# A change to a kernel

A Trainium2 kernel in Tile. Each change is traced through the code before it is run; then its result is given, and at the end why.

## The inputs

From the reference program:

~~~python
D_MODEL = 1024
BATCH = 1
SEQ = 512
DEPTH = 2
HEAD_DIM = 64
CONV_CH = 256
CONV_K = 31
SC_CH = 256
SC_K = 3
SWA_Q_HEADS = 4
SWA_KV_HEADS = 2
WINDOW = 128
BLOCK = 128
FOX_HEADS = 4
N_BUCKETS = 32
MAX_DISTANCE = 128
D_FF = 2816
N_BRANCH = 4
EPS = 1e-6
NEG_INF = -1e30
SWA_COLS = (SWA_Q_HEADS + 2 * SWA_KV_HEADS) * HEAD_DIM
FOX_COLS = 3 * FOX_HEADS * HEAD_DIM + FOX_HEADS
_SIZES = (CONV_CH, CONV_CH,
          SC_CH, SC_CH, SC_CH,
          SWA_Q_HEADS * HEAD_DIM, SWA_KV_HEADS * HEAD_DIM, SWA_KV_HEADS * HEAD_DIM,
          FOX_HEADS * HEAD_DIM, FOX_HEADS * HEAD_DIM, FOX_HEADS * HEAD_DIM, FOX_HEADS,
          N_BRANCH * D_MODEL)
SPLITS = tuple(int(s) for s in np.cumsum(_SIZES)[:-1])
IN_COLS = int(sum(_SIZES))
kernel_name = "hybrid_gated_conformer_shortconv_swa_fox"
_drawn_inputs = setup_inputs
def setup_inputs(seed: int = 0) -> dict:
    key = jax.random.key(seed)
    ks = jax.random.split(key, 32)
    L, D = DEPTH, D_MODEL
    return {
        "x": _normal(ks[0], (BATCH, SEQ, D), 1.0),
        "rel_bias": _normal(ks[1], (N_BUCKETS, SWA_Q_HEADS), 0.5),
        "ffn1_norm": 1.0 + _normal(ks[2], (L, D), 0.05),
        "ffn1_w_gate": _normal(ks[3], (L, D, D_FF), D ** -0.5),
        "ffn1_w_up": _normal(ks[4], (L, D, D_FF), D ** -0.5),
        "ffn1_w_down": _normal(ks[5], (L, D_FF, D), D_FF ** -0.5),
        "mix_norm": 1.0 + _normal(ks[6], (L, D), 0.05),
        "w_in": _normal(ks[7], (L, D, IN_COLS), D ** -0.5),
        "b_forget": 3.0 + _normal(ks[8], (L, FOX_HEADS), 0.5),
        "conf_dw": _normal(ks[9], (L, CONV_K, CONV_CH), CONV_K ** -0.5),
        "conf_dw_b": _normal(ks[10], (L, CONV_CH), 0.02),
        "conf_ln_g": 1.0 + _normal(ks[11], (L, CONV_CH), 0.05),
        "conf_ln_b": _normal(ks[12], (L, CONV_CH), 0.02),
        "conf_w_out": _normal(ks[13], (L, CONV_CH, D), CONV_CH ** -0.5),
        "sc_conv": _normal(ks[14], (L, SC_K, SC_CH), SC_K ** -0.5),
        "sc_w_out": _normal(ks[15], (L, SC_CH, D), SC_CH ** -0.5),
        "swa_q_norm": 1.0 + _normal(ks[16], (L, HEAD_DIM), 0.05),
        "swa_k_norm": 1.0 + _normal(ks[17], (L, HEAD_DIM), 0.05),
        "swa_sink": _normal(ks[18], (L, SWA_Q_HEADS), 0.5),
        "swa_w_o": _normal(ks[19], (L, SWA_Q_HEADS * HEAD_DIM, D), (SWA_Q_HEADS * HEAD_DIM) ** -0.5),
        "fox_q_norm": 1.0 + _normal(ks[20], (L, HEAD_DIM), 0.05),
        "fox_k_norm": 1.0 + _normal(ks[21], (L, HEAD_DIM), 0.05),
        "fox_w_o": _normal(ks[22], (L, FOX_HEADS * HEAD_DIM, D), (FOX_HEADS * HEAD_DIM) ** -0.5),
        "w_out": _normal(ks[23], (L, D, D), D ** -0.5),
        "ffn2_norm": 1.0 + _normal(ks[24], (L, D), 0.05),
        "ffn2_w_gate": _normal(ks[25], (L, D, D_FF), D ** -0.5),
        "ffn2_w_up": _normal(ks[26], (L, D, D_FF), D ** -0.5),
        "ffn2_w_down": _normal(ks[27], (L, D_FF, D), D_FF ** -0.5),
    }
def setup_inputs(seed=0):
    import zlib
    import numpy as np
    out = dict(_drawn_inputs(seed))
    spreads = {}
    factors = {'conf_dw_b': 3.4,
     'conf_ln_b': 7.088,
     'swa_q_norm': 8.0,
     'swa_k_norm': 8.0,
     'swa_sink': 29.626,
     'fox_q_norm': 6.609,
     'fox_k_norm': 5.872}
    for name, (base, spread) in spreads.items():
        noise = np.random.default_rng([zlib.crc32(name.encode()), seed]).standard_normal(out[name].shape)
        drawn = base * np.exp(spread * noise) if base else spread * noise
        out[name] = __import__('jax').numpy.asarray(drawn.astype(out[name].dtype))
    for name, factor in factors.items():
        out[name] = (out[name] * factor).astype(out[name].dtype)
    return out
~~~

## The kernel

This version passes the check below. Parts that the changes do not touch are left out, as marked.

~~~python
from collections import deque
from contextlib import ExitStack
import numpy as np
import concourse.bass as bass
from concourse import mybir
F32 = mybir.dt.float32
F32R = mybir.dt.float32r
BF16 = mybir.dt.bfloat16
AF = mybir.ActivationFunctionType
ALU = mybir.AluOpType
AX = mybir.AxisListType
P = 128
S = 512
NB = 4
D = 1024
KD = 8
FF = 2816
NF = 22
HALVES = ((0, 12), (12, 22))
EPS = 1e-6
NEG = -1e30
O_N1, O_NM, O_N2 = 0, 8, 16
O_DW = 24
O_DWB = O_DW + 62
O_LNG = O_DWB + 2
O_LNB = O_LNG + 2
O_SC = O_LNB + 2
O_AQ = O_SC + 6
O_AK, O_FQ, O_FK = O_AQ + 1, O_AQ + 2, O_AQ + 3
O_SK = O_AK + 3
O_BF = O_SK + 4
# ... lines 32 to 46 stand in the diff
    sb = ctx.enter_context(tc.tile_pool(name="sb", bufs=1))
    psp = ctx.enter_context(tc.tile_pool(name="ps", bufs=1, space=bass.MemoryType.PSUM))
    uid = [0]
    def T(shape, dt, tag, bufs=1):
        uid[0] += 1
        return sb.tile(shape, dt, tag=tag, bufs=bufs, name=f"{tag}_{uid[0]}")
    def PSM():
        uid[0] += 1
        return psp.tile([P, S], F32, tag="mm", bufs=6, name=f"mm_{uid[0]}")
    def PSB():
        uid[0] += 1
        return psp.tile([P, S], F32, tag="bg", bufs=2, name=f"bg_{uid[0]}")
    def TP():
        return T([P, S], F32, "tp", 5)
    def SM(n):
        return T([P, n], F32, f"sm{n}", 6)
    def LT(i, dt=F32R):
        return T([P, S], dt, f"L{i}")
    def f(ap):
        return ap.bitcast(F32)
    V, A = nc.vector, nc.scalar
    mm = nc.tensor.matmul
    def stt(o, i0, s, i1, a, b):
        V.scalar_tensor_tensor(out=o, in0=i0, scalar=s, in1=i1, op0=a, op1=b)
    def ts(o, i0, s1, s2, a, b=None):
        if b is None:
            V.tensor_scalar(out=o, in0=i0, scalar1=s1, scalar2=None, op0=a)
        else:
            V.tensor_scalar(out=o, in0=i0, scalar1=s1, scalar2=s2, op0=a, op1=b)
# ... lines 76 to 87 stand in the diff
    def cm(i):
        return ct[:, C_M + i:C_M + i + 1]
    def pc(l, o, n=1):
        return pt_[:, l * NPAR + o:l * NPAR + o + n]
    nchunk = wst.shape[0]
# ... lines 93 to 100 stand in the diff
            sched.append(("w", ci))
            ci += 1
        for kc in range(4):
            sched.append(("v", l * 4 + kc))
        for _ in range(n_mix_tail + per_ffn):
            sched.append(("w", ci))
            ci += 1
    assert ci == nchunk
    loaded = deque()
# ... lines 110 to 117 stand in the diff
        src = wst[i] if kind == "w" else wv[i]
        st = T([P, n], F32, "ws", 2)
# ... lines 120 to 128 stand in the diff
        return loaded.popleft()
    def kt(w, c=P):
        return [t.rearrange("p (k c) -> p k c", c=c) for t in w]
    def mm3(ps, w, xx, first, last):
        mm(ps, lhsT=w[0], rhs=xx[0], start=first, stop=False)
        mm(ps, lhsT=w[0], rhs=xx[1], start=False, stop=False)
        mm(ps, lhsT=w[1], rhs=xx[0], start=False, stop=last)
# ... lines 136 to 164 stand in the diff
        else:
# ... lines 166 to 178 stand in the diff
    def proj2(st, wa, pa, wb, pb):
        for k in range(KD):
            for w, ps in ((wa, pa), (wb, pb)):
                mm3(ps, (w[0][:, k, :], w[1][:, k, :]), st.x[k], k == 0, k == KD - 1)
    def down(hs, mg, nk, after):
        pss = [PSM() for _ in range(4)]
        for kc in range(nk):
            w = kt(nextw(), S)
            for c in range(4):
                for kk in range(2):
                    mm3(pss[c], (w[0][:, kk, c * P:(c + 1) * P], w[1][:, kk, c * P:(c + 1) * P]),
# ... lines 190 to 196 stand in the diff
                wg, wu = kt(nextw()), kt(nextw())
# ... lines 198 to 203 stand in the diff
                gs, us = TP(), TP()
                V.tensor_mul(gs, pg, st.rb)
                A.activation(gs, gs, AF.Silu)
                V.tensor_mul(us, pu, st.rb)
                V.tensor_mul(us, us, gs)
                i = 2 * (t - t0)
                h, hl = LT(i), LT(i + 1)
                split(h, hl, us)
                hs.append((h, hl))
            last = hi_ == 1
# ... lines 214 to 224 stand in the diff
    def setup():
        V.tensor_copy(idb, ident)
        V.tensor_copy(cmb, ct[:, C_CM:C_CM + P])
        rt = T([32, 4], F32, "rt")
        nc.gpsimd.dma_start(rt, relb)
        oh = TP()
        nc.gpsimd.dma_start(oh[0:32, 0:384], cst[0:32, C_OH:C_OH + 384])
        ng = TP()
        nc.gpsimd.dma_start(ng[0:4, 0:384], cst[0:4, C_NEG:C_NEG + 384])
        ps = PSB()
        mm(ps[0:4, 0:384], lhsT=rt, rhs=oh[0:32, 0:384], start=True, stop=True)
        br = TP()
        V.tensor_add(br[0:4, 0:384], ps[0:4, 0:384], ng[0:4, 0:384])
        scr = tc.dram_tile([4, P * 385], F32, name="toep")
        dst = bass.AP(tensor=scr.tensor, offset=scr.offset, ap=[[P * 385, 4], [385, P], [1, 384]])
        nc.gpsimd.dma_start(dst, br[0:4, 0:384].rearrange("p (o c) -> p o c", o=1).to_broadcast([4, P, 384]))
# ... lines 241 to 247 stand in the diff
                q.popleft()()
                n -= 1
        cacc = [None, None]
        uu = [None, None]
        def conv_taps(c, j0, j1):
            def go():
                if cacc[c] is None:
                    cacc[c] = T([P, S], F32, f"cacc{c}")
                for j in range(j0, j1):
# ... lines 257 to 263 stand in the diff
        def glu(c, pa, pb):
            sg, ca = TP(), TP()
            V.tensor_mul(sg, pb, rb)
            A.activation(sg, sg, AF.Sigmoid)
            V.tensor_mul(ca, pa, rb)
            u = T([P, 30 + S], F32, f"u{c}")
# ... lines 270 to 277 stand in the diff
            def mean():
                s["a"] = TP()
                V.tensor_add(s["a"], cacc[0], cacc[1])
                ps = PSB()
                mm(ps, lhsT=ones, rhs=s["a"], start=True, stop=True)
                for c in range(2):
                    stt(cacc[c], ps, -4.0, cacc[c], ALU.mult, ALU.add)
            def var():
                q0, q1 = TP(), TP()
                A.activation(q0, cacc[0], AF.Square, scale=2.0)
                A.activation(q1, cacc[1], AF.Square, scale=2.0)
                V.tensor_add(q0, q0, q1)
# ... lines 290 to 296 stand in the diff
                    V.tensor_mul(y, cacc[c], s["r"])
                    ts(y, y, pc(l, O_LNG + c), pc(l, O_LNB + c), ALU.mult, ALU.add)
                    A.activation(sg, y, AF.Sigmoid)
                    V.tensor_mul(y, y, sg)
                    hi, lo = LT(20 + 2 * c), LT(21 + 2 * c)
                    split(hi, lo, y)
# ... lines 303 to 364 stand in the diff
            ab, e, w, t = SM(16), SM(16), SM(16), SM(16)
            ts(ab, z, -1.0, None, ALU.mult)
            V.tensor_tensor(out=ab, in0=ab, in1=z, op=ALU.min)
            A.activation(e, ab, AF.Exp)
            ts(w, e, 1.0, None, ALU.add)
            A.activation(t, w, AF.Ln)
            stt(e, w, -1.0, e, ALU.add, ALU.subtract)
            V.reciprocal(w, w)
            V.tensor_mul(e, e, w)
            V.tensor_sub(t, t, e)
            stt(t, z, 0.0, t, ALU.min, ALU.subtract)
            lg = T([P, NB, 4, 32], F32, "L25")
            V.memset(lg, 0.0)
            t3 = t.rearrange("p (j h o) -> p j h o", j=NB, o=1)
            for c in range(4):
                ts(lg[:, :, :, c:c + 1], t3, 1.0 if c < 2 else -1.0, None, ALU.mult)
            ps = PSB()
            for j in range(NB):
                mm(ps[:, j * P:], lhsT=lg[:, j].rearrange("p h c -> p (h c)"), rhs=tri[:, 0:S - j * P],
                   start=j == 0, stop=j == NB - 1)
            hi, lo = LT(24), TP()
            A.copy(hi, ps)
            V.tensor_sub(lo, ps, f(hi))
            for o, m in ((bq, 0), (bk, 3)):
                t = TP()
                ts(t, lo, cm(m + 1), cm(m + 2), ALU.mult, ALU.add)
                stt(o, f(hi), cm(m), t, ALU.mult, ALU.add)
        fo = [(None, None), (None, None)]
        ptile = {}
        def fox_unit(h, i):
            def go():
                t, r = h // 2, slice(64 * (h % 2), 64 * (h % 2) + 64)
                if i == 0:
                    ptile["h"] = T([P, 2048], F32R, "pth").rearrange("p (q j c) -> p q j c", q=4, j=4)
                    ptile["l"] = T([P, 2048], F32R, "ptl").rearrange("p (q j c) -> p q j c", q=4, j=4)
                    V.memset(f(ptile["h"][:, 2, 3, :]), 0.0)
                    V.memset(f(ptile["l"][:, 2, 3, :]), 0.0)
                W = (i + 1) * P
                N = max(W, 256)
                qs_, hb = slice(i * P, (i + 1) * P), slice(32 * h, 32 * h + 4)
                ps = PSB()
                (qh, ql), (kh, kl) = fq[t], fk[t]
                mm(ps[:, 0:N], lhsT=qh[r, qs_], rhs=kh[r, 0:N], start=True, stop=False)
                mm(ps[:, qs_], lhsT=idb, rhs=cmb, start=False, stop=False)
                mm(ps[:, 0:N], lhsT=qh[r, qs_], rhs=kl[r, 0:N], start=False, stop=False)
                mm(ps[:, 0:N], lhsT=ql[r, qs_], rhs=kh[r, 0:N], start=False, stop=False)
                mm(ps[:, 0:N], lhsT=bq[hb, qs_], rhs=bk[hb, 0:N], start=False, stop=True,
                   tile_position=(32 * h, 0))
                nm, sm = SM(1), SM(1)
                V.tensor_reduce(nm, ps[:, 0:W], AX.X, ALU.max, negate=True)
                p = TP()
                A.activation(p[:, 0:W], ps[:, 0:W], AF.Exp, bias=nm, accum_out=sm)
                V.reciprocal(sm, sm)
                ts(p[:, 0:W], p[:, 0:W], sm, None, ALU.mult)
                pT = PSB()
                for j in range(i + 1):
                    nc.tensor.transpose(pT[:, j * P:(j + 1) * P], p[:, j * P:(j + 1) * P], ident)
                split(ptile["h"][:, i, 0:i + 1, :].rearrange("p j c -> p (j c)"),
                      ptile["l"][:, i, 0:i + 1, :].rearrange("p j c -> p (j c)"), pT[:, 0:W])
            return go
        def fox_out(h):
            def go():
                t, r = h // 2, slice(64 * (h % 2), 64 * (h % 2) + 64)
                if h % 2 == 0:
                    fo[t] = (LT(16 + 2 * t), LT(17 + 2 * t))
                ps = PSB()
                for j in range(NB):
                    q0 = min(j, 2)
                    v0, v1 = (z[:, j, P + t * P:P + (t + 1) * P] for z in (vh, vl))
                    p0, p1 = ptile["h"][:, q0:, j, :], ptile["l"][:, q0:, j, :]
                    o = ps[:, q0 * P:]
                    mm(o, lhsT=v0, rhs=p0, start=j == 0, stop=False)
                    mm(o, lhsT=v0, rhs=p1, start=False, stop=False)
                    mm(o, lhsT=v1, rhs=p0, start=False, stop=j == NB - 1)
                split(fo[t][0][r, :], fo[t][1][r, :], ps[r, :])
            return go
        aq, ak = [], [None]
        so = [(None, None), (None, None)]
        stile = {}
        def swa_unit(pr, n):
            def go():
                if n == 0:
                    stile["h"] = T([P, 2048], F32R, "pth").rearrange("p (h s c) -> p h s c", h=2, s=8)
                    stile["l"] = T([P, 2048], F32R, "ptl").rearrange("p (h s c) -> p h s c", h=2, s=8)
# ... lines 449 to 452 left out
                qs_ = slice(n * P, (n + 1) * P)
                c0 = max(n - 1, 0) * P
                (qh, ql), (kh, kl) = aq[pr], ak[0]
                s = TP().rearrange("p (h k) -> p h k", h=2)
                for hf in range(2):
                    r = slice(64 * hf, 64 * hf + 64)
                    ps = PSB()
                    mm3(ps[:, 0:256], (qh[r, qs_], ql[r, qs_]), (kh[r, c0:c0 + 256], kl[r, c0:c0 + 256]),
                        True, True)
                    V.tensor_add(s[:, hf, 0:W], ps[:, 0:W], bias[:, 2 * pr + hf, 256 - W:256])
                mx, es, sm = SM(2), SM(2), SM(2)
                sk = pc(l, O_SK + 2 * pr, 2)
# ... lines 465 to 467 left out
                A.activation(es, es, AF.Exp)
                ts(mx, mx, -1.0, None, ALU.mult)
                for hf in range(2):
                    A.activation(s[:, hf, 0:W], s[:, hf, 0:W], AF.Exp, bias=mx[:, hf:hf + 1],
# ... lines 472 to 474 left out
                pT = PSB()
                for hf in range(2):
                    ts(s[:, hf, 0:W], s[:, hf, 0:W], sm[:, hf:hf + 1], None, ALU.mult)
                    for b in range(nb):
                        nc.tensor.transpose(pT[:, hf * W + b * P:hf * W + (b + 1) * P],
                                            s[:, hf, b * P:(b + 1) * P], ident)
                sl = (slice(0, 1), slice(1, 3), slice(3, 5), slice(5, 8, 2))[n]
                split(stile["h"][:, :, sl, :], stile["l"][:, :, sl, :],
                      pT[:, 0:2 * W].rearrange("p (h b c) -> p h b c", h=2, b=nb))
            return go
        def swa_out(pr):
            def go():
                so[pr] = (LT(26 + 2 * pr), LT(27 + 2 * pr))
                for hf in range(2):
                    r = slice(64 * hf, 64 * hf + 64)
                    ps = PSB()
                    for n_, j in enumerate((0, 2, 1, 3)):
                        q0 = min(j, 2) * P
                        v0, v1 = vh[:, j, 0:P], vl[:, j, 0:P]
                        p0 = stile["h"][:, hf, 2 * j:2 * j + 2, :]
                        p1 = stile["l"][:, hf, 2 * j:2 * j + 2, :]
                        o = ps[:, q0:q0 + 256]
                        mm(o, lhsT=v0, rhs=p0, start=n_ == 0, stop=False, skip_group_check=True)
                        mm(o, lhsT=v0, rhs=p1, start=False, stop=False, skip_group_check=True)
# ... lines 499 to 551 stand in the diff
        def branch(ops, kind, work):
            for mg in range(2):
                wo = kt(nextw(), S)
                for c in range(4):
                    d = 4 * mg + c
                    w, pg, pp = kt(nextw()), PSM(), PSM()
                    proj(st, w, pg)
                    for kk in range(2):
                        mm3(pp, (wo[0][:, kk, c * P:(c + 1) * P], wo[1][:, kk, c * P:(c + 1) * P]),
                            ops[kk], kk == 0, kk == 1)
                    sg = TP()
                    V.tensor_mul(sg, pg, rb)
                    A.activation(sg, sg, AF.Sigmoid)
                    if kind == 0:
                        mg_[d] = LT(d, F32)
                        V.tensor_mul(mg_[d], pp, sg)
                    else:
                        V.tensor_mul(sg, pp, sg)
                        V.tensor_add(mg_[d], mg_[d], sg)
                    if kind == 3:
                        hi, lo = LT(mslots[d]), LT(mslots[d] + 1)
                        split(hi, lo, mg_[d])
                        mT.append((hi, lo))
# ... lines 575 to 588 stand in the diff
        pump(qf, 99)
# ... lines 590 to 614 stand in the diff
def _buckets():
    d = np.arange(P)
    big = 16 + (np.log(np.maximum(d, 1).astype(np.float32) / np.float32(16))
                / np.float32(np.log(8.0)) * np.float32(16)).astype(np.int32)
    return np.where(d < 16, d, np.minimum(big, 31))
def _constants():
    c = np.zeros((P, NCST), np.float32)
# ... lines 622 to 627 stand in the diff
    c[:, C_CM:C_CM + P] = np.where(p[None] <= p[:, None], 0.0, NEG)
    r = p % 32
# ... lines 630 to 635 stand in the diff
        if 0 <= dist < P:
            c[b[dist], C_OH + e] = 1.0
        else:
            c[:, C_NEG + e] = NEG
    return c
def _tiles_k8(w):
    n = w.shape[1] // P
    return w.reshape(KD, P, n, P).transpose(2, 1, 0, 3).reshape(n, P, 1024)
def _tiles_k2(w):
    kc = w.shape[0] // 256
    return w.reshape(kc, 2, P, 2, S).transpose(3, 0, 2, 1, 4).reshape(2, kc, P, 1024)
def _arrays(i):
    chunks, vals = [], []
    def ffn(l, n):
        g, u = _tiles_k8(i[f"ffn{n}_w_gate"][l]), _tiles_k8(i[f"ffn{n}_w_up"][l])
        d = _tiles_k2(i[f"ffn{n}_w_down"][l])
        for t0, t1 in HALVES:
            for t in range(t0, t1):
                chunks.extend([g[t], u[t]])
            for mg in range(2):
                chunks.extend(d[mg, t0 // 2:t1 // 2])
    par = []
    rep = lambda a: np.broadcast_to(a[None], (P, a.shape[0]))
    col = lambda a: np.tile(a, 2)[:, None]
    for l in range(2):
# ... lines 661 to 670 stand in the diff
        so = i["swa_w_o"][l].reshape(4, 64, D)[[0, 2, 1, 3]].reshape(256, D)
        for b, wo in ((1, i["sc_w_out"][l]), (2, so), (0, i["conf_w_out"][l]), (3, i["fox_w_o"][l])):
            o = _tiles_k2(wo)
            for mg in range(2):
                chunks.append(o[mg, 0])
                chunks.extend(gates[b * 8 + 4 * mg:b * 8 + 4 * mg + 4])
        o = _tiles_k2(i["w_out"][l])
        for mg in range(2):
            chunks.extend(o[mg])
        ffn(l, 2)
        par += [i["ffn1_norm"][l].reshape(KD, P).T, i["mix_norm"][l].reshape(KD, P).T,
                i["ffn2_norm"][l].reshape(KD, P).T]
        par += [i["conf_dw"][l][:, c * P:(c + 1) * P].T for c in range(2)]
        par += [i[n][l].reshape(2, P).T for n in ("conf_dw_b", "conf_ln_g", "conf_ln_b")]
        par += [i["sc_conv"][l][:, c * P:(c + 1) * P].T for c in range(2)]
        par += [col(i[n][l]) for n in ("swa_q_norm", "swa_k_norm", "fox_q_norm", "fox_k_norm")]
        par += [rep(i["swa_sink"][l][[0, 2, 1, 3]]), rep(i["b_forget"][l])]
    return {
        "xin": i["x"][0].T.reshape(KD, P, S).transpose(1, 0, 2),
        "wst": np.stack(chunks),
        "wv": np.concatenate(vals),
        "par": np.concatenate(par, axis=1),
        "relb": i["rel_bias"][:, [0, 2, 1, 3]],
        "cst": _constants(),
    }
def kernel(**inputs):
# ... lines 697 to 701 left out
    for name, a in _arrays({k: np.asarray(v) for k, v in inputs.items()}).items():
        a = np.ascontiguousarray(a)
        arrays[name] = a
        args.append(nc.dram_tensor(name, a.shape, mybir.dt.from_np(a.dtype), kind="ExternalInput").ap())
    args.append(nc.dram_tensor("out", (P, KD, S), F32, kind="ExternalOutput").ap())
# ... lines 707 to 710 left out
    return np.ascontiguousarray(got.transpose(1, 0, 2).reshape(D, S).T)[None]
~~~

## The check

Each version is built for the chip and then run in the instruction-level simulator with its race detector on. The run must end, and the outputs must be finite and agree with the reference within bounds. A version can fail by a data race, a semaphore race, a deadlock, NaN or inf, wrong values, a read of memory that it has not written, or a refusal by the build. The simulator fills memory that was never written with NaN and refuses most reads of bytes that still belong to an earlier tile. Tile gives a tile its slot at its first write; tiles of one tag take their slots in the order in which the code first writes them, while other ready work may be reordered; a deadlock over slots is found when the kernel is built. The race detector takes semaphore waits and drains, with what follows from them, as order. Queue order serves between TensorE's matmuls and transposes, except in the row-tile case below; on another engine it does not order a compute instruction's write after an earlier compute instruction's read, whatever the distance. It also counts as data races, when nothing orders them, two engines on one PSUM bank and 32-partition quadrant, reads included; two matmuls from different row tiles of one tiling mode into one bank and quadrant; and two Pool instructions in which different Q7 cores both read or both write the same 16 partitions, the cores being counted from each operand's start partition. A wait on an engine's compute instruction covers its earlier compute instructions. Most reads of SBUF or PSUM bytes last written under another tensor's name are refused, padding included.

## Change 1, to the kernel above

~~~diff
--- before.py
+++ after.py
@@ -32,15 +32,19 @@
 NPAR = O_BF + 4
 C_ONE = 0
 C_BD = 128
-C_ID = 256
-C_TRI = 384
-C_CM = 896
-C_M = 1024
-C_EPS = 1030
-C_OH = 1031
+C_BQ = 256
+C_ID = 384
+C_TRI = 512
+C_CM = 1024
+C_M = 1152
+C_EPS = 1158
+C_EPS64 = 1159
+C_OH = 1160
 C_NEG = C_OH + 384
 NCST = C_NEG + 384
 SWA_PAIRS = ((0, 2), (1, 3))
+ZORDER = ("ca0", "cb0", "ca1", "cb1", "aq0", "sc0", "aq1", "sx0", "ak", "sb0", "V",
+          "fq0", "sc1", "fq1", "sx1", "fk0", "sb1", "fk1")
 def _trunk(tc, xin, wst, wv, par, relb, cst, out):
     nc = tc.nc
     ctx = ExitStack()
@@ -76,12 +80,11 @@
     x = [T([P, S], F32, f"x{k}") for k in range(KD)]
     pt_ = T([P, 2 * NPAR], F32, "par")
     ct = T([P, C_OH], F32, "cst")
-    A.dma_start(pt_, par)
-    for k in range(KD):
-        A.dma_start(x[k], xin[:, k, :])
-    nc.gpsimd.dma_start(ct, cst[:, 0:C_OH])
+    nc.sync.dma_start(pt_, par)
+    eps64 = ct[:, C_EPS64:C_EPS64 + 1]
     ones = ct[:, C_ONE:C_ONE + P]
     bd = ct[:, C_BD:C_BD + P]
+    bq1 = ct[:, C_BQ:C_BQ + P]
     ident = ct[:, C_ID:C_ID + P]
     tri = ct[:, C_TRI:C_TRI + S]
     eps = ct[:, C_EPS:C_EPS + 1]
@@ -93,8 +96,8 @@
     sched = []
     ci = 0
     per_ffn = 2 * NF + 2 * (NF // 2)
-    n_mix_head = 8
-    n_mix_tail = 9 + 4 * (2 + 8) + 8
+    n_mix_head = ZORDER.index("V")
+    n_mix_tail = len(ZORDER) - 1 - n_mix_head + 4 * (2 + 8) + 8
     for l in range(2):
         n1 = per_ffn + n_mix_head
         for _ in range(n1):
@@ -110,8 +113,6 @@
     pos = [0]
     AHEAD = 2
     def load_one():
-        if pos[0] >= len(sched):
-            return
         kind, i = sched[pos[0]]
         pos[0] += 1
         n = 1024 if kind == "w" else 776
@@ -120,9 +121,29 @@
         wh = T([P, n], F32R, "wh", 3)
         wl = T([P, n], F32R, "wl", 3)
         nc.sync.dma_start(st, src)
-        A.copy(wh, st)
-        V.tensor_sub(wl, st, f(wh))
+        split(wh, wl, st)
         loaded.append((wh, wl))
+    def load_first():
+        ts_ = []
+        for i in range(2):
+            pos[0] += 1
+            ts_.append((T([P, 1024], F32, "ws", 2), T([P, 1024], F32R, "wh", 3), T([P, 1024], F32R, "wl", 3)))
+        nc.sync.dma_start(x[0], xin[:, 0, :])
+        for h in range(2):
+            sl = slice(512 * h, 512 * h + 512)
+            for i in range(2):
+                nc.sync.dma_start(ts_[i][0][:, sl], wst[i, :, sl])
+            for k in (1, 2, 3) if h == 0 else (4, 5, 6, 7):
+                nc.sync.dma_start(x[k], xin[:, k, :])
+        nc.sync.dma_start(ct, cst[:, 0:C_OH])
+        norm_split(st, 0)
+        for h in range(2):
+            sl = slice(512 * h, 512 * h + 512)
+            for t in ts_:
+                split(t[1][:, sl], t[2][:, sl], t[0][:, sl])
+            for k in (1, 2, 3) if h == 0 else (4, 5, 6, 7):
+                norm_split(st, k)
+        loaded.extend(t[1:] for t in ts_)
     def nextw():
         while len(loaded) <= AHEAD and pos[0] < len(sched):
             load_one()
@@ -136,29 +157,28 @@
     def split(o_hi, o_lo, src):
         A.copy(o_hi, src)
         V.tensor_sub(o_lo, src, f(o_hi))
-    def newton(r, r0, v, t, vscale=None):
-        stt(t, r0, -0.5, r0, ALU.mult, ALU.mult)
-        stt(t, v, eps, t, ALU.add, ALU.mult)
-        stt(r, t, 1.5, r0, ALU.add, ALU.mult)
-    def rstd(r, v, t, r0):
-        A.activation(r0, v, AF.Ln, bias=eps)
+    def rstd(r, v, r0, e=None):
+        e = eps if e is None else e
+        A.activation(r0, v, AF.Ln, bias=e)
         A.activation(r0, r0, AF.Exp, scale=-0.5)
-        newton(r, r0, v, t)
+        stt(r, r0, -0.5, r0, ALU.mult, ALU.mult)
+        stt(r, v, e, r, ALU.add, ALU.mult)
+        stt(r, r, 1.5, r0, ALU.add, ALU.mult)
     class Norm:
         pass
     def norm_begin(l, off):
         st = Norm()
-        st.l, st.off, st.hi, st.lo = l, off, [], []
+        st.l, st.off, st.x = l, off, []
         st.ss = None
         return st
-    def norm_tile(st, k):
+    def norm_split(st, k):
         g = pc(st.l, st.off + k)
         hi = T([P, S], F32R, f"xh{k}")
         lo = T([P, S], F32R, f"xl{k}")
         A.activation(hi, x[k], AF.Identity, scale=g)
         stt(lo, x[k], g, f(hi), ALU.mult, ALU.subtract)
-        st.hi.append(hi)
-        st.lo.append(lo)
+        st.x.append((hi, lo))
+    def norm_sq(st, k):
         if st.ss is None:
             st.ss = T([P, S], F32, "ss")
             A.activation(st.ss, x[k], AF.Square)
@@ -166,13 +186,13 @@
             sq = TP()
             A.activation(sq, x[k], AF.Square)
             V.tensor_add(st.ss, st.ss, sq)
-    def norm_end(st):
+    def norm_end(st, k0):
+        for k in range(k0, KD):
+            norm_sq(st, k)
         ps = PSB()
         mm(ps, lhsT=ones, rhs=st.ss, start=True, stop=True)
-        rb = T([P, S], F32, "rb")
-        rstd(rb, ps, TP(), TP())
-        st.rb = rb
-        st.x = list(zip(st.hi, st.lo))
+        st.rb = T([P, S], F32, "rb")
+        rstd(st.rb, ps, TP())
     def proj(st, w, ps):
         for k in range(KD):
             mm3(ps, (w[0][:, k, :], w[1][:, k, :]), st.x[k], k == 0, k == KD - 1)
@@ -190,7 +210,7 @@
                         hs[2 * kc + kk], kc == 0 and kk == 0, kc == nk - 1 and kk == 1)
                 if kc == nk - 1:
                     after(4 * mg + c, pss[c])
-    def ffn(st, nxt, fin=None):
+    def ffn(st, nxt, fin=None, mid=True):
         for hi_, (t0, t1) in enumerate(HALVES):
             hs = []
             for t in range(t0, t1):
@@ -198,6 +218,9 @@
                 pg, pu = PSM(), PSM()
                 if t == 0:
                     proj2(st, wg, pg, wu, pu)
+                    norm_end(st, 4 if mid else 0)
+                    if not mid:
+                        setup()
                 else:
                     proj(st, wg, pg)
                     proj(st, wu, pu)
@@ -214,11 +237,14 @@
             def after(d, ps):
                 stt(x[d], ps, 0.5, x[d], ALU.mult, ALU.add)
                 if last and nxt is not None:
-                    norm_tile(nxt, d)
+                    norm_split(nxt, d)
                 if last and fin is not None:
                     fin(d)
             for mg in range(2):
                 down(hs, mg, (t1 - t0) // 2, after)
+                if last and nxt is not None and mg == 0:
+                    for d in range(4):
+                        norm_sq(nxt, d)
     idb = T([P, P], BF16, "idb")
     cmb = T([P, P], BF16, "cmb")
     bias = T([P, 4, 256], F32, "bias")
@@ -241,7 +267,6 @@
         src = bass.AP(tensor=scr.tensor, offset=scr.offset + 127, ap=[[384, P], [P * 385, 4], [1, 256]])
         nc.gpsimd.dma_start(bias, src)
     def mixer(l, st, nxt):
-        rb = st.rb
         qa, qs, qf = deque(), deque(), deque()
         def pump(q, n):
             while n > 0 and q:
@@ -257,7 +282,7 @@
                     w = pc(l, O_DW + c * 31 + j)
                     src = uu[c][:, j:j + S]
                     if j == 0:
-                        ts(cacc[c], src, w, pc(l, O_DWB + c), ALU.mult, ALU.add)
+                        A.activation(cacc[c], src, AF.Identity, bias=pc(l, O_DWB + c), scale=w)
                     else:
                         stt(cacc[c], src, w, cacc[c], ALU.mult, ALU.add)
             return go
@@ -270,8 +295,8 @@
             uu[c] = u
             V.memset(u[:, 0:30], 0.0)
             V.tensor_mul(u[:, 30:30 + S], ca, sg)
-            for j in range(0, 31, 2):
-                qa.append(conv_taps(c, j, min(31, j + 2)))
+            for j in range(31):
+                qa.append(conv_taps(c, j, j + 1))
         confT = []
         def layernorm():
             s = {}
@@ -290,7 +315,7 @@
                 ps = PSB()
                 mm(ps, lhsT=ones, rhs=q0, start=True, stop=True)
                 s["r"] = TP()
-                rstd(s["r"], ps, TP(), TP())
+                rstd(s["r"], ps, TP())
             def act(c):
                 def go():
                     y, sg = TP(), TP()
@@ -303,62 +328,17 @@
                     confT.append((hi, lo))
                 return go
             qa.extend([mean, var, act(0), act(1)])
-        def qknorm(ps, g, scale, li):
+        def qknorm(ps, off, isq, li):
             z, sq = TP(), TP()
             V.tensor_mul(z, ps, rb)
             A.activation(sq, z, AF.Square)
             pb = PSB()
-            mm(pb, lhsT=bd, rhs=sq, start=True, stop=True)
-            r = TP()
-            rstd(r, pb, sq, TP())
-            if scale != 1.0:
-                ts(z, z, g, scale, ALU.mult, ALU.mult)
-                V.tensor_mul(z, z, r)
-            else:
-                stt(z, z, g, r, ALU.mult, ALU.mult)
+            mm(pb, lhsT=bq1 if isq else bd, rhs=sq, start=True, stop=True)
+            rstd(sq, pb, TP(), eps64 if isq else eps)
+            stt(z, z, pc(l, off), sq, ALU.mult, ALU.mult)
             hi, lo = LT(li), LT(li + 1)
             split(hi, lo, z)
             return hi, lo
-        for c in range(2):
-            wa, wb = kt(nextw()), kt(nextw())
-            pa, pb = PSM(), PSM()
-            if c == 0:
-                proj2(st, wa, pa, wb, pb)
-                ps = PSB()
-                for j in range(NB):
-                    mm(ps[:, j:j + 1], lhsT=st.ss[:, j * P:(j + 1) * P], rhs=ones[:, 0:1],
-                       start=True, stop=True)
-                rc = T([P, NB], F32, "rc")
-                rstd(rc, ps[:, 0:NB], SM(4), SM(4))
-            else:
-                proj(st, wa, pa)
-                proj(st, wb, pb)
-            glu(c, pa, pb)
-            pump(qa, 1)
-        fq, fk = [], []
-        for dst, off, scale, base in ((fq, O_FQ, 0.125, 8), (fk, O_FK, 1.0, 12)):
-            for t in range(2):
-                w, ps = kt(nextw()), PSM()
-                proj(st, w, ps)
-                dst.append(qknorm(ps, pc(l, off), scale, base + 2 * t))
-                pump(qa, 1)
-        pv = [PSM() for _ in range(NB)]
-        for kc in range(4):
-            w = kt(nextw(), 388)
-            for j in range(NB):
-                for kk in range(2):
-                    xh, xl = st.x[2 * kc + kk]
-                    sl = slice(j * P, (j + 1) * P)
-                    mm3(pv[j][:, 0:388], (xh[:, sl], xl[:, sl]), (w[0][:, kk, :], w[1][:, kk, :]),
-                        kc == 0 and kk == 0, kc == 3 and kk == 1)
-            pump(qa, 1)
-        vh, vl = T([P, NB, 384], F32R, "vh"), T([P, NB, 384], F32R, "vl")
-        fl = T([P, NB, 4], F32, "fl")
-        for j in range(NB):
-            vv = TP()
-            ts(vv[:, 0:388], pv[j][:, 0:388], rc[:, j:j + 1], None, ALU.mult)
-            split(vh[:, j, :], vl[:, j, :], vv[:, 0:384])
-            V.tensor_add(fl[:, j, :], vv[:, 384:388], pc(l, O_BF, 4))
         bq, bk = T([P, S], F32R, "bq"), T([P, S], F32R, "bk")
         def forget():
             z = fl.rearrange("p j h -> p (j h)")
@@ -499,53 +479,92 @@
                         mm(o, lhsT=v1, rhs=p0, start=False, stop=n_ >= 2, skip_group_check=True)
                     split(so[pr][0][r, :], so[pr][1][r, :], ps[r, :])
             return go
-        forget()
-        for pr in range(2):
+        zp = {}
+        fq, fk = [None] * 2, [None] * 2
+        scT = []
+        vh, vl = T([P, NB, 384], F32R, "vh"), T([P, NB, 384], F32R, "vl")
+        fl = T([P, NB, 4], F32, "fl")
+        rc = T([P, NB], F32, "rc")
+        def values():
+            pv = [PSM() for _ in range(NB)]
+            for kc in range(4):
+                w = kt(nextw(), 388)
+                for j in range(NB):
+                    sl = slice(j * P, (j + 1) * P)
+                    for kk in range(2):
+                        xh, xl = st.x[2 * kc + kk]
+                        mm3(pv[j][:, 0:388], (xh[:, sl], xl[:, sl]), (w[0][:, kk, :], w[1][:, kk, :]),
+                            kc == 0 and kk == 0, kc == 3 and kk == 1)
+                pump(qa, 2)
+            for j in range(NB):
+                c = rc[:, j:j + 1]
+                A.activation(vh[:, j, :], pv[j][:, 0:384], AF.Identity, scale=c)
+                stt(vl[:, j, :], pv[j][:, 0:384], c, f(vh[:, j, :]), ALU.mult, ALU.subtract)
+                stt(fl[:, j, :], pv[j][:, 384:388], c, pc(l, O_BF, 4), ALU.mult, ALU.add)
+            forget()
+        def evacuate(z, ps):
+            c = int(z[-1]) if z[-1].isdigit() else 0
+            if z in ("ca0", "ca1"):
+                zp[z] = ps
+            elif z in ("cb0", "cb1"):
+                glu(c, zp[f"ca{c}"], ps)
+            elif z in ("aq0", "aq1"):
+                aq.append(qknorm(ps, O_AQ, True, 16 + 2 * c))
+            elif z == "ak":
+                ak[0] = qknorm(ps, O_AK, False, 20)
+            elif z in ("fq0", "fq1"):
+                fq[c] = qknorm(ps, O_FQ, True, 8 + 2 * c)
+            elif z in ("fk0", "fk1"):
+                fk[c] = qknorm(ps, O_FK, False, 12 + 2 * c)
+            elif z in ("sc0", "sc1"):
+                su = T([P, 2 + S], F32, "su")
+                zp["su"] = su
+                V.memset(su[:, 0:2], 0.0)
+                V.tensor_mul(su[:, 2:2 + S], ps, rb)
+            elif z in ("sx0", "sx1"):
+                su, t = zp["su"], TP()
+                V.tensor_mul(t, ps, rb)
+                V.tensor_mul(su[:, 2:2 + S], su[:, 2:2 + S], t)
+            else:
+                su, t, b = zp["su"], TP(), TP()
+                V.tensor_mul(b, ps, rb)
+                A.activation(t, su[:, 0:S], AF.Identity, scale=pc(l, O_SC + 3 * c))
+                for j in (1, 2):
+                    stt(t, su[:, j:j + S], pc(l, O_SC + 3 * c + j), t, ALU.mult, ALU.add)
+                V.tensor_mul(t, t, b)
+                hi, lo = LT(22 + 2 * c), LT(23 + 2 * c)
+                split(hi, lo, t)
+                scT.append((hi, lo))
+        wa, wb = kt(nextw()), kt(nextw())
+        pa, pb_ = PSM(), PSM()
+        proj2(st, wa, pa, wb, pb_)
+        norm_end(st, 4)
+        rb = st.rb
+        pr_ = PSB()
+        for j in range(NB):
+            mm(pr_[:, j:j + 1], lhsT=st.ss[:, j * P:(j + 1) * P], rhs=ones[:, 0:1], start=True, stop=True)
+        rstd(rc, pr_[:, 0:NB], SM(4))
+        evacuate("ca0", pa)
+        evacuate("cb0", pb_)
+        for z in ZORDER[2:]:
+            if z == "V":
+                values()
+                for h in range(4):
+                    for i in range(NB):
+                        qf.append(fox_unit(h, i))
+                    qf.append(fox_out(h))
+                continue
             w, ps = kt(nextw()), PSM()
             proj(st, w, ps)
-            aq.append(qknorm(ps, pc(l, O_AQ), 0.125, 16 + 2 * pr))
-            pump(qa, 1)
-        w, ps = kt(nextw()), PSM()
-        proj(st, w, ps)
-        ak[0] = qknorm(ps, pc(l, O_AK), 1.0, 20)
-        for pr in range(2):
-            for n in range(NB):
-                qs.append(swa_unit(pr, n))
-            qs.append(swa_out(pr))
-        for h in range(4):
-            for i in range(NB):
-                qf.append(fox_unit(h, i))
-            qf.append(fox_out(h))
-        pump(qa, 1)
-        scT = []
-        for c in range(2):
-            w, ps = kt(nextw()), PSM()
-            proj(st, w, ps)
-            sc = TP()
-            V.tensor_mul(sc, ps, rb)
-            pump(qa, 1)
-            pump(qs, 1)
-            w, ps = kt(nextw()), PSM()
-            proj(st, w, ps)
-            sx = TP()
-            V.tensor_mul(sx, ps, rb)
-            su = T([P, 2 + S], F32, "su", 1)
-            V.memset(su[:, 0:2], 0.0)
-            V.tensor_mul(su[:, 2:2 + S], sc, sx)
-            ts(sc, su[:, 0:S], pc(l, O_SC + 3 * c), None, ALU.mult)
-            for j in (1, 2):
-                stt(sc, su[:, j:j + S], pc(l, O_SC + 3 * c + j), sc, ALU.mult, ALU.add)
-            pump(qa, 1)
-            pump(qs, 1)
-            w, ps = kt(nextw()), PSM()
-            proj(st, w, ps)
-            V.tensor_mul(sx, ps, rb)
-            V.tensor_mul(sc, sc, sx)
-            hi, lo = LT(22 + 2 * c), LT(23 + 2 * c)
-            split(hi, lo, sc)
-            scT.append((hi, lo))
-            pump(qa, 1)
-            pump(qs, 1)
+            evacuate(z, ps)
+            if z == "ak":
+                for pr in range(2):
+                    for n in range(NB):
+                        qs.append(swa_unit(pr, n))
+                    qs.append(swa_out(pr))
+            pump(qa, 2 if z[0] != "f" else 1)
+            if z != "ak":
+                pump(qs, 1)
         mg_ = [None] * KD
         mT = []
         mslots = (8, 10, 12, 14, 20, 24, 26, 28)
@@ -575,14 +594,14 @@
                     work()
         def w0():
             pump(qa, 2)
-            pump(qs, 1)
-        def w1():
-            pump(qa, 1)
-            pump(qf, 1)
+            pump(qs if qs else qf, 1)
         branch(scT, 0, w0)
         pump(qs, 99)
         pump(qa, 99)
         layernorm()
+        def w1():
+            pump(qa, 1)
+            pump(qf, 1)
         branch(so, 1, w1)
         pump(qa, 99)
         branch(confT, 2, lambda: pump(qf, 2))
@@ -590,25 +609,22 @@
         branch(fo, 3, lambda: None)
         def after(d, ps):
             V.tensor_add(x[d], ps, x[d])
-            norm_tile(nxt, d)
+            norm_split(nxt, d)
         for mg in range(2):
             down(mT, mg, 4, after)
+            if mg == 0:
+                for d in range(4):
+                    norm_sq(nxt, d)
     st = norm_begin(0, O_N1)
-    for k in range(KD):
-        norm_tile(st, k)
-    norm_end(st)
-    setup()
+    load_first()
     for l in range(2):
         sm_ = norm_begin(l, O_NM)
-        ffn(st, sm_)
-        norm_end(sm_)
+        ffn(st, sm_, mid=l > 0)
         s2 = norm_begin(l, O_N2)
         mixer(l, sm_, s2)
-        norm_end(s2)
         if l == 0:
             st = norm_begin(1, O_N1)
             ffn(s2, st)
-            norm_end(st)
         else:
             ffn(s2, None, lambda d: nc.sync.dma_start(out[:, d, :], x[d]))
     ctx.close()
@@ -622,6 +638,7 @@
     p = np.arange(P)
     c[:, C_ONE:C_ONE + P] = 1.0 / D
     c[:, C_BD:C_BD + P] = (p[:, None] // 64 == p[None] // 64) / 64.0
+    c[:, C_BQ:C_BQ + P] = p[:, None] // 64 == p[None] // 64
     c[:, C_ID:C_ID + P] = np.eye(P)
     c[:, C_TRI:C_TRI + P] = p[:, None] <= p[None]
     c[:, C_TRI + P:C_TRI + S] = 1.0
@@ -630,6 +647,7 @@
     for i, m in enumerate((r == 0, r == 1, (r == 2) | (r == 3), r == 2, r == 3, (r == 0) | (r == 1))):
         c[:, C_M + i] = m
     c[:, C_EPS] = EPS
+    c[:, C_EPS64] = 64 * EPS
     b = _buckets()
     for e in range(384):
         dist = 255 - e
@@ -661,10 +679,12 @@
         w = i["w_in"][l]
         ffn(l, 1)
         sl = lambda a, n=P: np.arange(a, a + n)
-        head = [sl(0), sl(256), sl(128), sl(384), sl(1792), sl(1920), sl(2048), sl(2176)]
-        tail = [np.concatenate([sl(1280 + 64 * a, 64), sl(1280 + 64 * b, 64)]) for a, b in SWA_PAIRS]
-        tail += [sl(1536), sl(768), sl(1024), sl(512), sl(896), sl(1152), sl(640)]
-        chunks.extend(_tiles_k8(w[:, np.concatenate(head + tail)]))
+        cols = {"ak": sl(1536)}
+        for c in range(2):
+            for z, o in (("ca", 0), ("cb", 256), ("sb", 512), ("sc", 768), ("sx", 1024), ("fq", 1792), ("fk", 2048)):
+                cols[f"{z}{c}"] = sl(o + P * c)
+            cols[f"aq{c}"] = np.concatenate([sl(1280 + 64 * h, 64) for h in SWA_PAIRS[c]])
+        chunks.extend(_tiles_k8(w[:, np.concatenate([cols[z] for z in ZORDER if z != "V"])]))
         wv = w[:, np.concatenate([sl(1664), sl(2304, 256), sl(2560, 4)])]
         vals.append(wv.reshape(4, 2, P, 388).transpose(0, 2, 1, 3).reshape(4, P, 776))
         gates = _tiles_k8(w[:, 2564:])
~~~

### Trace

**Step 1, inventory.**
- Constants: `C_BQ` at 256, `C_EPS64` at 1159, `C_OH` to 1160; `ZORDER` gives the column order.
- Loads: `par`, `x`, `ct` go through `nc.sync`; views `eps64`, `bq1` are added.
- Schedule: `n_mix_head` and `n_mix_tail` come from `ZORDER`; `load_one` loses its guard; `load_first` fills two `ws`/`wh`/`wl` tiles in halves.
- Norm: `rstd` works in place with `e`; `norm_tile` becomes `norm_split` plus `norm_sq`; `norm_end(st, k0)` moves after `proj2`.
- ffn: `mid`, `setup()` inside t == 0, early `norm_sq(nxt, 0..3)`.
- Mixer: tap 0 on ScalarE, one tap per queue entry, new `qknorm`, `values`, `evacuate`, new pump order; `w0` may pump `qf`.
- Host: `C_BQ`, `C_EPS64`, the `cols` dictionary.

**Step 2, constants.** `C_TRI`=512 plus 512 ends at 1024, `C_CM` ends at 1152, `C_M` takes 1152..1157, then 1158 and 1159. `ct` is `[P, C_OH]`=1160 columns, and its DMA covers `cst[:, 0:C_OH]`. Both new host columns are filled (`c[:, C_BQ:C_BQ + P] = ...`, `c[:, C_EPS64] = 64 * EPS`). Every view lies in written bytes.

**Step 3, does SBUF still hold everything?** Bytes per partition, rounded to 32: x 16384, xh/xl 32768, par 896, ct 4640, ws 8192, wh/wl 24576, tp 10240, L0..L29 61440, pth/ptl 16384, cacc 4096, u 4352, vh/vl 12288, fl 64, rc 32, bq/bk 4096, su 2080, ss and rb 4096, idb/cmb 512, bias 4096, rt 32, sm16/4/2/1 384+576. The sum is 212224. "SBUF — State Buffer" in the Trainium skill gives 224 KiB less 16 KiB, about 208 KiB. That leaves about 600 bytes; growth is 512, from `ct`. It fits by the printed tags, narrowly; a small builder reservation cannot be seen.

**Step 4, chunk order.** `ZORDER.index("V")`=10 and its length is 18, so the tail is 7+40+8=55 and the mixer has 65 w chunks, as before (8+57). The host emits 17 column tiles in the same `ZORDER`. Consumption is ca0, cb0 by `proj2`, then `ZORDER[2:]`, with four v chunks at "V", where `sched` puts them. Offsets match the splits: sb 512, sc 768, sx 1024, fq 1792, fk 2048, ak 1536; aq takes `SWA_PAIRS[c]`. No chunk meets the wrong evacuation.

**Step 5, `load_first`.** `pos` reaches 2. `ws` has 2 slots, both first written by half-0 DMAs; half 1 follows. `par` is issued before, so `pc` in `norm_split(st, 0)` has a writer that Tile makes it wait for. Splits cover 0:512 and 512:1024 of both tiles. `st.x` is appended 0, then 1,2,3, then 4..7, the order `proj` indexes. The third chunk's `ws` waits for chunk 0's splits, which need only its own DMAs.

Can chunk 3's `wh` deadlock? It needs a slot among 3, and chunk 0 is released by `proj2`. `proj2` reads only `st.x` and chunks 0 and 1, all written earlier in the code. `norm_sq`, later on the ScalarE queue, is not an input of `proj2`. No cycle. The removed guard is repeated by `pos[0] < len(sched)` in `nextw`.

**Step 6, norm statistics: is each square summed once?** Layer 0's first ffn has `mid=False`, so `norm_end(st, 0)` does 0..7. Every other norm gets 0..3 from the `mg == 0` block of ffn or mixer, then 4..7 from `norm_end(st, 4)`. Are x[4..7] unchanged by then? Their next update is the following `down`'s `after`, issued later, so yes. `ss` and `rb` have one slot each; the last reads of the old tiles (matmuls with `st.ss`, products with `rb`) precede the new first write in code. `gs`/`us` read `st.rb` only after `norm_end`. xh/xl are rewritten in `down`, after all projections of the old norm.

**Step 7, `rstd` in place.** r = -0.5·r0², then (v+e)·r, then (r+1.5)·r0: the Newton step. In `qknorm`, r is `sq`, which the matmul reads first; Tile orders that write-after-read. With `bq1` the sum is 64·mean and e = 64·EPS, giving 0.125·rstd, the old scale. Only one PSUM tensor enters each `stt`, and the pointer scalar is in SBUF.

**Step 8, taps.** ScalarE Identity computes src·w + bias, the same as the old `ts`. Two glu calls queue 62 taps, in order per channel. `pump(qa, 99)` before `layernorm()` drains them all. `layernorm` then queues 4 items, and `w1` pumps 8 times before `confT` is needed.

**Step 9, `values`.** `vh` is pv·c rounded to F32R, `vl` is pv·c − vh, `fl` is pv·c + bias with width 4 throughout. `rc` is written before the loop reaches "V". All 384 columns of each j are written. `forget()` follows `fl`. The four `pv` tiles fit in 6 mm slots; `ca1` is held only until `cb1`, and pumped work uses bg tiles.

**Step 10, does queued attention read something unwritten?** `qs` has 10 entries from "ak". Pumps: sb0 takes unit(0,0), where `aq[0]`, `ak[0]` and `bias` exist. "V" then writes `vh` and pumps no `qs`. fq0, sc1, fq1 take units 1..3; sx1 takes `swa_out(0)`, after `vh`. fk0, sb1, fk1 take unit(1,0..2). `w0` takes unit(1,3) and `swa_out(1)`, then 6 `qf` entries: unit(0,0..3), `fox_out(0)`, unit(1,0).

Here `fox_out(0)` writes L16/L17 and `fox_unit(0,0)` takes `pth`/`ptl`. The last aq and stile readers are those two qs entries, both earlier, because `qs if qs else qf` empties `qs` first. All fq/fk are present. `w1` takes 8 more and branch 2 the last 6.

**Step 11, other shared L tags.** L24/L25 serve `forget` at "V" before scT[1] at sb1. L22/L23 serve scT[0] until branch 0 ends, then conf. L20/L21 serve ak until `swa_out(1)`, then conf. L26..L29 serve so until branch 1 ends, then mslots. `su` of c=0 is last read at sb0, before sc1 takes the slot; `memset` and the product write all 514 columns before sb reads.

**Step 12, tp slots.** The largest simultaneous need in one piece is `var`'s q0, q1, r0 and r, four of 5. `qknorm` needs three and setup two. `s["r"]` stays across branch work with four left, while a `fox_unit` or branch needs one each. A later-coded tp tile can be an input of an earlier one's release, as `us` is for `gs`, but both fit in the 5 slots.

**Step 13, setup moved.** It runs after the first `norm_end`, and its results (`idb`, `cmb`, `bias`) are first read in the mixer. `ct` is loaded before `ones` is used. The parts left out in `swa_unit` are untouched and cannot be judged.

**Step 14, weighing.** No fault was found. The riskiest new access is the early `fox_unit`/`fox_out` in `w0` over `pth`, L16 and L17, closed by `pump(qs if qs else qf, 1)`. The next risk is the SBUF margin of about 600 bytes. The forecast is a pass.

Verdict before the run: it passes the check (chance of passing: 88 in 100).

### Result

The version passed the check.

## Why change 1 passed

A near version read memory that it had not written, or went out of bounds:

~~~text
RuntimeError: Attempt to read data for sbuf tensor vh_420_2504 (id: 363) accessed memory that's uninitialized
~~~

From that version to this one:

~~~diff
--- before.py
+++ after.py
@@ -497,5 +497,4 @@
                             kc == 0 and kk == 0, kc == 3 and kk == 1)
                 pump(qa, 2)
-                pump(qs, 1)
             for j in range(NB):
                 c = rc[:, j:j + 1]
~~~

The tight place is `swa_out(0)`, whose matmuls take `vh[:, j, 0:P]` and `vl[:, j, 0:P]`. These tiles are written only in the last loop of `values()`, by `A.activation(vh[:, j, :], ...)` and the `stt` below it. `qs` fills at "ak", before "V", so the pump count decides.

Here "sb0" pumps `swa_unit(0, 0)`. `values()` pumps only `qa`, then "fq0", "sc1" and "fq1" pump units 1 to 3, and "sx1" pumps `swa_out(0)`, after the writes.

The near version adds `pump(qs, 1)` to each of the four `kc` trips. Trips 0 to 2 issue units 1 to 3, and trip 3 issues `swa_out(0)` before the `j` loop. No earlier write to that `vh` tile exists for Tile to order the read after, so the read finds unwritten bytes. The message names `vh_420_2504`; the reading instruction, likely the first `lhsT=v0` matmul of `swa_out(0)`, is not named. The rule comes from the message and the check: for most reads, a matmul's `lhsT` here, a tile's bytes must be written before they are read. That trace order fixes this comes from the code.

In the kernel before the change, the `vh` and `vl` writes stood above the first `qs.append`, so no pump count could reach them early.

On a chip. No chip run of this version is shown, and a pass in the simulator leaves that open.

The trace in hindsight. Step 10 decided it: it counts the `qs` pumps, notes that "V" "pumps no `qs`", and places `swa_out(0)` at sx1, "after `vh`". Step 14 ranks a different access as riskiest, the early fox work; the near run shows the `vh` order was at least as tight.

Step 11 is false in a detail: "L20/L21 serve ak until `swa_out(1)`". `swa_out` reads no `ak`; its last reader is `swa_unit(1, 3)`, one entry earlier. The conclusion stands.

Step 12 overcounts: `var` names four tp tiles but never needs four at once. `r0` is first written from `ps`, after the `tensor_add` has read `q1` and the matmul has read `q0`, so both are done by then. The count still errs on the safe side of 5.

Step 3's sum recounts to 212224, leaving about 600 bytes; the pass settles that doubt for the build. Step 10's `swa_unit` reads rest partly on left-out lines, as step 13 admits.

To carry over. When projections are reordered and attention units are pumped from a queue, count the pumps up to the first entry that reads each tile and check that its writes are already traced, including pumps inside the function that produces the tile.
